# A change to a kernel

A Trainium2 kernel in raw Bass. Each change is traced through the code before it is run; then its result is given, and at the end why.

## The inputs

From the reference program:

~~~python
D_MODEL = 1024
BATCH = 1
SEQ = 1024
DEPTH = 1
DEC_BATCH = 8
DEC_SEQ = 1
PAST_LEN = 4096
PAGE_SIZE = 128
H_A = 4
DK_A = 32
DV_A = 2 * DK_A
W_A = H_A * DV_A
Q_BLOCK = 128
D_LRU = D_MODEL // 2
N_LRU_BLOCKS = 8
LRU_BLOCK = D_LRU // N_LRU_BLOCKS
CONV_W = 4
LRU_C = 8.0
H_C = 4
DH_C = 64
W_C = H_C * DH_C
DIL_PATTERNS = ((128, 1), (512, 4), (2048, 16))
MAX_WINDOW = 2048
D_MIX = W_A + D_LRU + W_C
SPLIT_SIZES = (W_A, W_A, W_A, W_A, D_LRU, D_LRU, W_C, W_C, W_C, W_C)
D_IN = sum(SPLIT_SIZES)
RMS_EPS = 1e-6
kernel_name = "hymba_diffattn_rglru_dilated_step"
_drawn_inputs = setup_inputs
def setup_inputs(seed: int = 0) -> dict:
    key = jax.random.key(seed)
    ks = jax.random.split(key, 26)
    n_pages = PAST_LEN // PAGE_SIZE
    n_used = DEC_BATCH * n_pages
    n_pool = n_used + max(1, n_used // 4)
    w_buf = min(MAX_WINDOW, PAST_LEN)
    page_table = jax.random.permutation(ks[0], n_pool)[:n_used].reshape(DEC_BATCH, n_pages).astype(jnp.int32)
    u = jax.random.uniform(ks[1], (DEPTH, D_LRU), jnp.float32, 0.9, 0.999)
    a0 = u ** (1.0 / LRU_C)
    lru_lambda = jnp.log(a0) - jnp.log1p(-a0)
    return {
        "x_prompt": _normal(ks[2], (BATCH, SEQ, D_MODEL)),
        "x_sample": _normal(ks[3], (DEC_BATCH, DEC_SEQ, D_MODEL)),
        "cache_a_k": _normal(ks[4], (DEPTH, n_pool, PAGE_SIZE, H_A, 2 * DK_A)),
        "cache_a_v": _normal(ks[5], (DEPTH, n_pool, PAGE_SIZE, H_A, DV_A)),
        "state_conv": _normal(ks[6], (DEPTH, DEC_BATCH, CONV_W - 1, D_LRU)),
        "state_lru": _normal(ks[7], (DEPTH, DEC_BATCH, D_LRU), 0.5),
        "cache_c_k": _normal(ks[8], (DEPTH, DEC_BATCH, w_buf, H_C, DH_C)),
        "cache_c_v": _normal(ks[9], (DEPTH, DEC_BATCH, w_buf, H_C, DH_C)),
        "page_table": page_table,
        "ln_pre": 1.0 + _normal(ks[10], (DEPTH, D_MODEL), 0.05),
        "ln_post": 1.0 + _normal(ks[11], (DEPTH, D_MODEL), 0.05),
        "w_in": _normal(ks[12], (DEPTH, D_MODEL, D_IN), D_MODEL ** -0.5),
        "w_out": _normal(ks[13], (DEPTH, D_MIX, D_MODEL), D_MIX ** -0.5),
        "lam_q1": _normal(ks[14], (DEPTH, DK_A), 0.1),
        "lam_k1": _normal(ks[15], (DEPTH, DK_A), 0.1),
        "lam_q2": _normal(ks[16], (DEPTH, DK_A), 0.1),
        "lam_k2": _normal(ks[17], (DEPTH, DK_A), 0.1),
        "subln_g": 1.0 + _normal(ks[18], (DEPTH, DV_A), 0.05),
        "conv_w": _normal(ks[19], (DEPTH, CONV_W, D_LRU), CONV_W ** -0.5),
        "conv_b": _normal(ks[20], (DEPTH, D_LRU), 0.01),
        "w_rgate": _normal(ks[21], (DEPTH, N_LRU_BLOCKS, LRU_BLOCK, LRU_BLOCK), LRU_BLOCK ** -0.5),
        "b_rgate": _normal(ks[22], (DEPTH, D_LRU), 0.01),
        "w_igate": _normal(ks[23], (DEPTH, N_LRU_BLOCKS, LRU_BLOCK, LRU_BLOCK), LRU_BLOCK ** -0.5),
        "b_igate": _normal(ks[24], (DEPTH, D_LRU), 0.01),
        "lru_lambda": lru_lambda,
    }
def setup_inputs(seed=0):
    import zlib
    import numpy as np
    out = dict(_drawn_inputs(seed))
    spreads = {}
    factors = {'lam_q1': 3.442,
     'lam_k1': 8.0,
     'lam_q2': 8.0,
     'lam_k2': 5.517,
     'b_rgate': 22.058,
     'b_igate': 8.0}
    for name, (base, spread) in spreads.items():
        noise = np.random.default_rng([zlib.crc32(name.encode()), seed]).standard_normal(out[name].shape)
        drawn = base * np.exp(spread * noise) if base else spread * noise
        out[name] = __import__('jax').numpy.asarray(drawn.astype(out[name].dtype))
    for name, factor in factors.items():
        out[name] = (out[name] * factor).astype(out[name].dtype)
    return out
~~~

## The kernel

This version passes the check below. Parts that the changes do not touch are left out, as marked.

~~~python
from contextlib import ExitStack
import concourse.bass as bass
from concourse import mybir
P = 128
S = 1024
NB = 8
SW = S + NB
D = 1024
KT = D // P
HA, DKA = 4, 32
HC, DHC = 4, 64
HCA = 2 * HA
W_BR = 256
# ... lines 14 to 24 left out
CW = SW // 3
# ... lines 26 to 31 left out
TILES = [("qa0", 0), ("qa1", 128), ("ka0", 256), ("ka1", 384), ("va0", 512), ("va1", 640),
# ... lines 33 to 36 left out
NAMES = [n for n, _ in TILES]
NT = len(TILES)
TI = {n: t for t, n in enumerate(NAMES)}
# ... lines 40 to 53 left out
assert all(v_step(NCH * b) >= s + 3 for s, b in MAX_AT.items())
PICK_AT = {v_step(NCH * b + NCH - 1) + 4: b for b in range(NB)}
C_STEP = {(13 + b) * KT: b for b in range(NB)}
JOBS = [(8 * 1 + 2, "param", 0, 0), (8 * 1 + 5, "state", 0, 0),
        (8 * 4 + 1, "rows", 0, 0), (8 * 8 + 1, "rows", 1, 0), (8 * 12 + 1, "rows", 2, 0),
        (8 * 16 + 1, "rows", 3, 0), (8 * 16 + 3, "tail", 0, 0)]
for _n in ("ka0", "ka1", "va0", "va1", "vc0", "vc1", "kc0", "kc1"):
    for _h in range(2):
        JOBS.append((8 * (TI[_n] + 1) + 3 + 3 * _h, "turn", _n, _h))
for _s, _b in C_STEP.items():
    JOBS.append((_s + 7, "cpv", _b, 0))
JOBS.sort()
JOB_NO = {(k, a, h): i for i, (_, k, a, h) in enumerate(JOBS)}
JOB_AT = {s: i for i, (s, _, _, _) in enumerate(JOBS)}
TURNS = [j for j in JOBS if j[1] == "turn"]
assert len(JOB_AT) == len(JOBS)
NQ = S // P
UNITS = [(h, q) for h in range(HA + HC) for q in range(NQ)]
# ... lines 72 to 75 left out
for _u in range(-1, NU):
    if _u + 1 < NU:
        ITEMS += [("s", _u + 1, c) for c in range(2 if UNITS[_u + 1][0] < HA else 1)]
# ... lines 79 to 83 left out
NS_BEFORE = [sum(x[0] == "s" for x in ITEMS[:i + 1]) for i in range(len(ITEMS))]
# ... lines 85 to 88 left out
def build(nc, a, o):
    with ExitStack() as ctx:
        def sem(name):
            return ctx.enter_context(nc.semaphore(name))
        top = [0]
        def at(name, shape, dt=F32):
            size = 4
            for n in shape[1:]:
                size *= n
            size = -(-size // 32) * 32
            t = nc.alloc_sbuf_tensor_at(name, shape, dt, offset=top[0])
            top[0] += size
            return t
# ... lines 102 to 104 left out
        top[0] = base
        xh, xl = at("xh", [P, KT, SW], F32R), at("xl", [P, KT, SW], F32R)
        x_end = top[0]
        top[0] = base
# ... lines 109 to 111 left out
        PT = [at(f"PT{i}", [P, NQ, P]) for i in range(2)]
        assert top[0] <= x_end
        top[0] = base
        mh, ml = at("mh", [P, KT, SW], F32R), at("ml", [P, KT, SW], F32R)
        w_base = x_end
        top[0] = w_base
        wraw = [at(f"wraw{i}", [P, KT, P]) for i in range(3)]
        wh = [at(f"wh{i}", [P, KT, P], F32R) for i in range(2)]
        wl = [at(f"wl{i}", [P, KT, P], F32R) for i in range(2)]
        passing = [at(f"passing{i}", [P, SW]) for i in range(3)]
        w_end = top[0]
# ... lines 123 to 136 stand in the diff
        acc = at("acc", [P, W_BR])
        acc_c = at("acc_c", [P, W_BR])
        qrep_c = at("qrep_c", [P, W_BR])
        prow, srow = at("prow", [NB, DL]), at("srow", [4 * NB, DL])
        top[0] -= 4 * 2 * DL
# ... lines 142 to 151 stand in the diff
        xb_base = p_base + 8 * 4 * SW
        nat_base = top[0]
        nat = [at(f"nat{i}", [P, NQ, P]) for i in range(2)]
        p_end = top[0]
        top[0] = xb_base
        xraw = [at(f"xraw{i}", [P, D]) for i in range(3)]
        g_pre = at("g_pre", [P, D])
# ... lines 159 to 165 stand in the diff
        wo_raw = [at(f"wo_raw{i}", [P, D]) for i in range(4)]
# ... lines 167 to 173 stand in the diff
        rows = [at(f"rows{i}", [NB, 4 * P]) for i in range(2)]
        bdiag = at("bdiag", [P, 4, 2, P])
        res_a, res_c = at("res_a", [P, NB, 24]), at("res_c", [P, NB, 12])
# ... lines 177 to 203 left out
        sp = at("sp", [P, 6, 4])
# ... lines 205 to 209 left out
        top[0] -= 4 * 6 * DKA
        w1 = at("w1", [P, 12, 32])
        assert top[0] <= nc.sbuf_usable_end, (top[0], nc.sbuf_usable_end)
        ps = ctx.enter_context(nc.psum_tensor("ps", [P, 8, 512], F32))
        flat = ps[:].rearrange("p b n -> p (b n)")
        JB, RB, VB = 5, 6, 7
        gate_d = dram("gate_d", [len(GATES), P, SW])
        q_d = dram("q_d", [2, NB, W_BR])
        sn_d = dram("sn_d", [2, NB, HCA])
        x_d, xs_d = a["x_prompt"][0], a["x_sample"].rearrange("b t d -> (b t) d")
        w_in = a["w_in"][0].rearrange("(kt p) n -> p kt n", p=P)
        w_out = a["w_out"][0].rearrange("(kt p) n -> kt p n", p=P)
# ... lines 222 to 226 left out
        y_p, y_s = y_p[0], y_s.rearrange("b t d -> (b t) d")
        nat_out = {n: t.rearrange("l b (s p) h d -> p (l b s) (h d)", p=P)
                   for n, t in (("ka", ak_p), ("va", av_p), ("kc", ck_p), ("vc", cv_p))}
# ... lines 230 to 235 stand in the diff
        k_in = [sem(f"k_in{i}") for i in range(2)]
        v_in = [sem(f"v_in{i}") for i in range(3)]
        q_in = [sem(f"q_in{i}") for i in range(2)]
# ... lines 239 to 241 left out
        nat_out_done = [sem(f"nat_out{i}") for i in range(2)]
        rows_out = [sem(f"rows_out{i}") for i in range(2)]
        snat_out = sem("snat_out")
        q_out = sem("q_out")
        gate_out = [sem(f"gate_out{i}") for i in range(3)]
        gate_in = sem("gate_in")
        misc_out = sem("misc_out")
        stack_in = [sem(f"stack_in{i}") for i in range(2)]
        va_in, vc_nat_in = sem("va_in"), sem("vc_nat_in")
        wo_in = [sem(f"wo_in{i}") for i in range(4)]
        res_in = [sem(f"res_in{i}") for i in range(2)]
        gpost_in = sem("gpost_in")
        y_out = [sem(f"y_out{i}") for i in range(2)]
# ... lines 255 to 265 left out
        evac = sem("evac")
        gated = sem("gated")
        job = sem("job")
# ... lines 269 to 276 left out
        kc_used, mxc_done, mc_done = sem("kc_used"), sem("mxc_done"), sem("mc_done")
# ... lines 278 to 280 left out
        split_done = sem("split_done")
# ... lines 282 to 293 left out
        mix_c = sem("mix_c")
# ... lines 295 to 297 left out
        woh_done, wol_done = sem("woh_done"), sem("wol_done")
# ... lines 299 to 302 left out
        X_ORDER = [NQ] + list(range(NQ))
# ... lines 304 to 310 left out
        def gate_no(t, c):
            return 3 * sum(kind(i) == "gate" for i in range(t)) + c + 1
        def slot_of(name):
            return PASSING.index(name) % 3
        def passing_free(eng, name):
            i = PASSING.index(name)
            if i >= 3:
                before = PASSING[i - 3]
                if before[0] == "v":
                    eng.wait_ge(job, JOB_NO["turn", before, 1] + 1)
                else:
                    n = sum(slot_of(g) == slot_of(before) for g in GATES[:GATE_AT[before] + 1])
                    eng.wait_ge(gate_out[slot_of(before)], 16 * n)
# ... lines 324 to 331 stand in the diff
                b = ITEMS[i - 2]
                if b[0] == "s":
                    eng.wait_ge(score_read, SCORE_NO[b] + 1)
# ... lines 335 to 338 left out
        ALL_CHUNKS = 3 * NT
        NGATE = 3 * len(GATES)
        def stage1_over(eng):
            eng.wait_ge(proj, ALL_CHUNKS)
            eng.wait_ge(evac, ALL_CHUNKS)
            eng.wait_ge(gated, NGATE)
            eng.wait_ge(job_out, len(JOBS))
            for i in range(3):
                eng.wait_ge(gate_out[i], 16 * sum(slot_of(g) == i for g in GATES))
# ... lines 348 to 352 left out
        def _(sp):
            n_const = [0]
            def load(dst, src, slow=False):
                sp.dma_start(dst, src, allow_slow_non_contiguous=slow).then_inc(consts_in, 16)
                n_const[0] += 1
            def load_x(i):
# ... lines 359 to 361 left out
                src = x_d[s * P:(s + 1) * P, :] if s < NQ else xs_d
                n = P if s < NQ else NB
                sp.dma_start(xraw[i % 3][0:n, :], src).then_inc(x_in[i % 3], 16)
# ... lines 365 to 381 left out
            for i in range(3, NQ + 1):
                load_x(i)
                if i == 6:
                    sp.wait_ge(early_out, 2)
                    sp.dma_start(q_d[0], rows[1][:, 0:W_BR]).then_inc(q_out, 16)
# ... lines 387 to 408 left out
            assert n_const[0] == NCONST, n_const
# ... lines 410 to 412 left out
            for step in range(PSTEPS + 8):
                t, kt = divmod(step, KT)
                if kt == 0 and 1 <= t and t + 2 < NT:
                    load_w(t + 2)
                ji = JOB_AT.get(step - 1)
                if ji is not None:
                    _, k, arg, h = JOBS[ji]
                    if k == "turn" and h == 1:
# ... lines 421 to 423 left out
                        sp.dma_start(nat_out[arg[:2]][:, :, f:f + P], nat[i][:]).then_inc(nat_out_done[i], 16)
                        turn_no[0] += 1
                    if k == "rows":
                        sp.wait_ge(job_out, ji + 1)
                        r = rows[arg % 2]
                        n = (("qa", "ka"), ("va", "vc"), ("qc", "kc"), None)[arg]
                        if n is None:
                            sp.dma_start(cs[:, 2, :], r[:]).then_inc(rows_out[1], 16)
                        else:
                            for i, m in enumerate(n):
# ... lines 434 to 436 left out
                                sp.dma_start(dst, r[:, i * W_BR:(i + 1) * W_BR]).then_inc(rows_out[arg % 2], 16)
# ... lines 438 to 455 left out
                if b is not None:
                    if b >= 1:
                        sp.wait_ge(kc_used, b)
# ... lines 459 to 461 left out
                    if b >= 2:
                        sp.wait_ge(job, JOB_NO["cpv", b - 2, 0] + 1)
                    for i, r in enumerate(C_ROWS):
                        sp.dma_start(vc[b % 2][:, i, :], ccv[b, r, :]).then_inc(vc_in[b % 2], 16)
                if kt == 1 and t >= 1 and t - 1 < NT and kind(t - 1) == "gate":
                    sp.wait_ge(gated, gate_no(t - 1, 2))
# ... lines 468 to 479 stand in the diff
                    last = UNITS.index((hh - 2, NQ - 1))
                    sp.wait_ge(scored, ITEM_NO["s", last, 1 if hh - 2 < HA else 0] + 1)
                if hh < HA:
                    for c in range(2):
# ... lines 484 to 492 stand in the diff
                    for g in range(2):
# ... lines 494 to 501 stand in the diff
                if q == 1 and h >= 1 and h + 1 < 8:
                    load_stack(h + 1)
                if u == UNITS.index((HA, 2)):
                    sp.wait_ge(stack_in[1], stacked(3))
                    sp.dma_start(v_c[:], nat_out["vc"]).then_inc(vc_nat_in, 16)
                if u - 3 in LRU_AT:
# ... lines 508 to 510 left out
                    sp.dma_start(lr_p[0, 0, f * P:(f + 1) * P].unsqueeze(1), tile_of[f"xb{f}"][:, S - 1:S],
# ... lines 512 to 523 left out
            def load_wo(k):
                if k >= 4:
                    sp.wait_ge(wol_done, k - 3)
# ... lines 527 to 532 stand in the diff
            sp.wait_ge(ml_done, KT + 1)
            def load_res(s):
                if s >= 2:
                    sp.wait_ge(y_add, s - 1)
                src = x_d[s * P:(s + 1) * P, :] if s < NQ else xs_d
                sp.dma_start(x_res[s % 2][0:P if s < NQ else NB, :], src).then_inc(res_in[s % 2], 16)
# ... lines 539 to 544 left out
            for s in range(NQ + 1):
                sp.wait_ge(y_add, s + 1)
                n = P if s < NQ else NB
                dst = y_p[s * P:(s + 1) * P, :] if s < NQ else y_s
                sp.dma_start(dst, y_sb[s % 2][0:n, :]).then_inc(y_out[s % 2], 16)
                if s + 2 <= NQ:
# ... lines 551 to 557 left out
        def _(pool):
# ... lines 559 to 563 left out
            def split_w(t):
# ... lines 565 to 567 left out
                pool.tensor_tensor(wl[t % 2][:], wraw[t % 3][:], wh[t % 2][:].bitcast(F32), ALU.subtract)\
                    .then_inc(wl_done, 1)
            def load_k(n):
# ... lines 571 to 573 left out
                pool.indirect_dma_start(kbuf[n % 2][:].rearrange("p s d -> p (s d)"), None, ck,
                                        bass.IndirectOffsetOnAxis(ap=index[:, b:b + 1], axis=0),
                                        element_offset=c * CH * W_BR).then_inc(k_in[n % 2], 16)
            def load_v(m):
# ... lines 578 to 580 left out
                pool.indirect_dma_start(vbuf[m % 3][:].rearrange("p s d -> p (s d)"), None, cv,
                                        bass.IndirectOffsetOnAxis(ap=index[:, b:b + 1], axis=0),
                                        element_offset=c * CH * W_BR).then_inc(v_in[m % 3], 16)
# ... lines 584 to 600 left out
            split_w(1)
            pool.wait_ge(index_done, 1)
            for n in range(2):
# ... lines 604 to 635 stand in the diff
                pool.wait_ge(y_nrm, s + 1)
                pool.wait_ge(res_in[s % 2], 16 * (s // 2 + 1))
                pool.tensor_tensor(y_sb[s % 2][0:n, :], y_sb[s % 2][0:n, :], x_res[s % 2][0:n, :], ALU.add)\
                    .then_inc(y_add, 1)
        @block.scalar
        def _(act):
# ... lines 642 to 646 left out
            def split_w(t):
# ... lines 648 to 650 left out
                act.activation(wh[t % 2][:], wraw[t % 3][:], ACT.Copy).then_inc(wh_done, 1)
            def x_high(i):
                s = X_ORDER[i]
                w = P if s < NQ else NB
                for h in range(2):
                    u = 2 * i + h
                    act.wait_ge(x_turned, u + 1)
                    src = ps[:, u % 5, 0:4 * w].rearrange("p (k n) -> p k n", n=w)
                    act.activation(xh[:, 4 * h:4 * h + 4, s * P:s * P + w], src, ACT.Copy).then_inc(xh_done, 1)
            act.wait_ge(setup_done, 1)
            for i, s in enumerate(X_ORDER):
                n = P if s < NQ else NB
# ... lines 663 to 668 left out
                act.activation(rstd[0:n, i:i + 1], ss[0:n, i:i + 1], ACT.Sqrt, bias=eps[0:n, 0:1], scale=1.0 / D)\
# ... lines 670 to 674 left out
                if i == 5:
                    act.wait_ge(early, 2)
                    act.activation(us[:, 0:2, :], ps[:, JB, 0:16].rearrange("p (t b) -> p t b", b=NB), ACT.Copy)\
                       .then_inc(early_out, 1)
                if i == 6:
                    act.wait_ge(early, 3)
                    act.activation(rows[1][:, 0:W_BR], ps[0:NB, JB, 0:W_BR], ACT.Copy).then_inc(early_out, 1)
            x_high(NQ)
            def evacuate(t):
# ... lines 684 to 686 left out
                if t in (TI["xb0"], TI["xb1"], TI["xb2"], TI["xb3"]) or (t < 2):
                    act.wait_ge(xl_done, 18)
                for c in range(3):
                    act.wait_ge(proj, 3 * t + c + 1)
                    src = ps[:, bank_of(t, c), 0:CW]
                    ins = act.activation(d[:, c * CW:(c + 1) * CW], src, ACT.Tanh if k == "gate" else ACT.Copy,
                                         scale=0.5 if k == "gate" else 1.0)
                    if c == 2 and k != "gate" and t >= 2:
                        ins = act.activation(us[:, t, :], src[:, CW - NB:CW], ACT.Copy)
                    ins.then_inc(evac, 1)
            turn_no = [0]
            def job_evac(ji):
                _, k, arg, h = JOBS[ji]
                act.wait_ge(job, ji + 1)
                if k == "param":
                    ins = act.activation(pT[:], ps[:, JB, 0:32].rearrange("p (f n) -> p f n", n=8), ACT.Copy)
                elif k == "state":
                    ins = act.activation(sT[:], ps[:, JB, 0:128].rearrange("p (f n) -> p f n", n=32), ACT.Copy)
                elif k == "rows":
# ... lines 706 to 711 left out
                    ins = act.activation(rows[arg % 2][:], ps[0:NB, JB, :], ACT.Copy)
# ... lines 713 to 716 left out
                elif k == "turn":
                    i = turn_no[0] // 2
                    if i >= 2:
                        act.wait_ge(nat_out_done[i % 2], 16 * (i // 2))
# ... lines 721 to 730 left out
            def sample_events(step):
# ... lines 732 to 744 left out
                if step in PICK_AT:
                    b = PICK_AT[step]
                    act.wait_ge(picked, b + 1)
                    act.activation(res_a[:, b, :], ps[:, RB, 0:24], ACT.Copy).then_inc(res_done, 1)
                b = C_STEP.get(step - 3)
                if b is not None:
                    act.wait_ge(subc_done, b + 1)
                    if b >= 2:
                        act.wait_ge(job, JOB_NO["cpv", b - 2, 0] + 1)
# ... lines 754 to 756 left out
                if b is not None:
                    act.wait_ge(picked_c, b + 1)
                    act.activation(res_c[:, b, :], ps[:, RB, 32:44], ACT.Copy).then_inc(res_c_done, 1)
# ... lines 760 to 765 left out
            for step in range(PSTEPS + 8):
                t, kt = divmod(step, KT)
                if kt == 0:
                    if t >= 1:
                        evacuate(t - 1)
                    if 1 <= t and t + 1 < NT:
# ... lines 772 to 786 left out
            def exps(u):
                h, q = UNITS[u]
                w = (q + 1) * P
                for c in range(2 if h < HA else 1):
# ... lines 791 to 798 left out
            def pt_evac(u):
                h, q = UNITS[u]
                for g in range(2 if q >= 4 else 1):
# ... lines 802 to 806 left out
                    act.activation(PT[u % 2][:, 4 * g:4 * g + nb, :],
                                   ps[:, 4 + i % 2, 0:nb * P].rearrange("p (k n) -> p k n", n=P), ACT.Copy)\
                       .then_inc(pt_out, 1)
            def core_evac(u):
# ... lines 811 to 813 left out
                d = tile_of[("qa0", "qa1", "qc0", "qc1")[h // 2]]
                act.wait_ge(split_done, 4 * (h // 2 + 1))
                act.activation(d[r:r + 64, q * P:(q + 1) * P], ps[r:r + 64, RB, 128:256],
                               ACT.Copy).then_inc(core_out, 1)
            def lru_gates(f):
# ... lines 819 to 827 left out
                   .then_inc(lru_a, 1)
                act.wait_ge(lru_a, 3 * f + 1)
                act.activation(TMP[1][:, 0:S], TMP[1][:, 0:S], ACT.Tanh, bias=nc4[:, f:f + 1], scale=nc4[:, f:f + 1])\
# ... lines 831 to 836 stand in the diff
                if 1 <= u <= NU:
                    pt_evac(u - 1)
                if u >= 2:
# ... lines 840 to 869 left out
            for k, n in enumerate(MIX):
                if n[0] == "x":
                    act.wait_ge(lru_mix, k - 1)
                elif n[1] == "a":
                    act.wait_ge(nrm_done, k + 1)
                else:
# ... lines 876 to 882 stand in the diff
            for s in range(NQ + 1):
                n = P if s < NQ else NB
                src = flat[0:n, (s % 3) * D:(s % 3 + 1) * D]
# ... lines 886 to 888 left out
                act.activation(y_sb[s % 2][0:n, :], src, ACT.Square, accum_out=yss[0:n, s:s + 1]).then_inc(y_sq, 1)
                act.wait_ge(y_sq, s + 1)
                act.activation(yrs[0:n, s:s + 1], yss[0:n, s:s + 1], ACT.Sqrt, bias=eps[0:n, 0:1], scale=1.0 / D)\
                   .then_inc(y_rt, 1)
        @block.vector
        def _(dve):
# ... lines 895 to 904 left out
            def x_low(i):
                s = X_ORDER[i]
                w = P if s < NQ else NB
                for h in range(2):
                    u = 2 * i + h
                    dve.wait_ge(xh_done, u + 1)
                    src = ps[:, u % 5, 0:4 * w].rearrange("p (k n) -> p k n", n=w)
                    dve.tensor_tensor(xl[:, 4 * h:4 * h + 4, s * P:s * P + w], src,
                                      xh[:, 4 * h:4 * h + 4, s * P:s * P + w].bitcast(F32), ALU.subtract)\
                       .then_inc(xl_done, 1)
            dve.wait_ge(first_in, 32)
            for i, s in enumerate(X_ORDER):
                n = P if s < NQ else NB
# ... lines 918 to 927 left out
            x_low(NQ)
# ... lines 929 to 932 left out
            link(dve.tensor_tensor(neglam[:], lam2[:, 1:2], lam2[:, 0:1], ALU.subtract))
            dve.tensor_scalar(neglam[:], neglam[:], LAM_INIT, None, ALU.subtract).then_inc(s_dve, 1)
            def gate_chunks(t):
                d = passing[slot_of(NAMES[t])]
                for c in range(3):
                    dve.wait_ge(evac, 3 * t + c + 1)
                    src = ps[:, bank_of(t, c), 0:CW]
                    part = d[:, c * CW:(c + 1) * CW]
                    if c == 2:
                        link(dve.scalar_tensor_tensor(out=us[:, t, :], in0=part[:, CW - NB:CW], scalar=1.0,
                                                      in1=src[:, CW - NB:CW], op0=ALU.add, op1=ALU.mult))
                    dve.scalar_tensor_tensor(out=part, in0=part, scalar=1.0, in1=src, op0=ALU.add, op1=ALU.mult)\
                       .then_inc(gated, 1)
            def new_scores(e):
                w, d = ((HCA, DKA), (HC, DHC))[e]
                dve.wait_ge(job_out, JOB_NO["rows", 2 * e, 0] + 1)
# ... lines 949 to 952 left out
                link(dve.tensor_tensor(tmp, r[:, 0:W_BR], r[:, W_BR:2 * W_BR], ALU.mult))
# ... lines 954 to 976 left out
            def subtract_max(b):
                dve.wait_ge(m_done, b + 1)
                dve.tensor_tensor(sc[b % 2][:], sc[b % 2][:], m_a[:, b, :].unsqueeze(1).to_broadcast([P, PPP, HCA]),
                                  ALU.subtract).then_inc(sub_done, 1)
# ... lines 981 to 984 left out
            def c_scores(b):
# ... lines 986 to 993 left out
                link(dve.tensor_tensor(prod[:, 0:3, :], kc[:], qrep_c[:].unsqueeze(1).to_broadcast([P, 3, W_BR]), ALU.mult))
                dve.tensor_reduce(sc_c[b % 2][:], prod[:, 0:3, :].rearrange("p s (h d) -> p s h d", d=DHC), AX, ALU.add)\
                   .then_inc(kc_used, 1)
                dve.wait_ge(kc_used, b + 1)
                link(dve.tensor_reduce(mx_c[:, b, :], sc_c[b % 2][:].rearrange("p s h -> p h s"), AX, ALU.max))
                dve.tensor_tensor(mx_c[:, b, :], mx_c[:, b, :], sn_c[:, b, :], ALU.max).then_inc(mxc_done, 1)
            def sample_events(step):
# ... lines 1001 to 1013 left out
                if b is not None:
                    dve.wait_ge(mc_done, b + 1)
                    dve.tensor_tensor(sc_c[b % 2][:], sc_c[b % 2][:], m_c[:, b, :].unsqueeze(1).to_broadcast([P, 3, HC]),
                                      ALU.subtract).then_inc(subc_done, 1)
# ... lines 1018 to 1022 left out
            for step in range(PSTEPS + 8):
                t, kt = divmod(step, KT)
                if kt == 0 and 1 <= t and kind(t - 1) == "gate":
# ... lines 1026 to 1031 left out
                if step == 2 * KT - 1:
                    dve.wait_ge(job_out, JOB_NO["param", 0, 0] + 1)
# ... lines 1034 to 1044 left out
                    link(dve.tensor_tensor(sp[:, 4, :], sp[:, 4, :], e, ALU.mult))
                    link(dve.tensor_scalar(sp[:, 5, :], pT[:, :, 7], -1.0, 0.0, ALU.mult, ALU.max))
                    link(dve.tensor_tensor(sp[:, 4, :], sp[:, 4, :], sp[:, 5, :], ALU.add))
# ... lines 1048 to 1058 stand in the diff
                    dve.wait_ge(scored, ITEM_NO[it] + 1)
                    if k >= 2:
                        dve.wait_ge(exped, k - 1)
                    dve.tensor_tensor_reduce(T[k % 2][:, 0:w], score_bank(it)[:, 0:w], mask[:, S - w:S], -scale, 3.0e38,
                                             ALU.add, ALU.min, negmax[:, k % 4:k % 4 + 1]).then_inc(score_read, 1)
            def probs(u):
                h, q = UNITS[u]
                w = (q + 1) * P
                n = 2 if h < HA else 1
# ... lines 1068 to 1071 left out
                if h < HA:
# ... lines 1073 to 1077 left out
            def conv(f):
                x, y = tile_of[f"xb{f}"], TMP[0]
# ... lines 1080 to 1092 left out
            for u in range(NU + 1):
# ... lines 1094 to 1102 left out
                if u - 2 in LRU_AT:
                    f = LRU_AT[u - 2]
                    dve.wait_ge(lru_a, 3 * f + 3)
                    dve.scalar_tensor_tensor(out=TMP[1][:, 0:S], in0=tile_of[f"xb{f}"][:, 0:S], scalar=1.0,
# ... lines 1107 to 1113 left out
                    dve.tensor_tensor_scan(tile_of[f"xb{f}"][:, 0:S], TMP[3][:, 0:S], TMP[2][:, 0:S], 0.0,
                                           ALU.mult, ALU.add).then_inc(lru_h, 1)
                if u - 5 in LRU_AT:
                    f = LRU_AT[u - 5]
                    h = tile_of[f"xb{f}"]
# ... lines 1119 to 1122 left out
                if u in NORM_AT:
                    p = NORM_AT[u]
                    t = tile_of[f"qa{p}"]
                    dve.wait_ge(core_out, 2 * NQ * (p + 1))
# ... lines 1127 to 1130 left out
                if u - 4 in NORM_AT:
                    p = NORM_AT[u - 4]
                    t = tile_of[f"qa{p}"]
# ... lines 1134 to 1143 left out
            dve.tensor_tensor(m_a[:], sn_a[:], m_a[:], ALU.subtract).then_inc(s_dve, 1)
# ... lines 1145 to 1218 left out
            for p in range(2):
# ... lines 1220 to 1223 left out
                dve.scalar_tensor_tensor(out=t[:, 0:S], in0=t[:, 0:S], scalar=0.5, in1=TMP[p][:, 0:S],
                                         op0=ALU.mult, op1=ALU.mult).then_inc(mix_c, 1)
            for k, n in enumerate(MIX):
                dve.wait_ge(mh_done, k + 1)
                if k == 6:
                    dve.wait_ge(mix_c, 2)
                dve.tensor_tensor(ml[:, k, NB:SW], tile_of[n][:, 0:S], mh[:, k, NB:SW].bitcast(F32), ALU.subtract)\
                   .then_inc(ml_done, 1)
            dve.wait_ge(mh_done, KT + 1)
            dve.wait_ge(smix, 1)
            dve.tensor_tensor(ml[:, :, 0:NB], mix, mh[:, :, 0:NB].bitcast(F32), ALU.subtract).then_inc(ml_done, 1)
            dve.wait_ge(gpost_in, 16)
            for s in range(NQ + 1):
                n = P if s < NQ else NB
                src = flat[0:n, (s % 3) * D:(s % 3 + 1) * D]
# ... lines 1239 to 1243 left out
        def _(pe):
# ... lines 1245 to 1274 left out
            def job_pe(ji):
# ... lines 1276 to 1284 left out
                elif k == "rows":
                    pe.wait_ge(evac, 3 * (4 * arg + 4))
# ... lines 1287 to 1291 left out
                elif k == "turn":
                    t = TI[arg]
                    pe.wait_ge(evac, 3 * (t + 1))
# ... lines 1295 to 1297 left out
                elif k == "cpv":
# ... lines 1299 to 1301 left out
                    for i in range(3):
                        ins = pe.matmul(ps[32 * i:32 * i + HC, JB, 0:W_BR], ex_c[b % 2][:, i, :], vc[b % 2][:, i, :],
                                        start=True, stop=True)
                ins.then_inc(job, 1)
# ... lines 1306 to 1310 left out
            def pick_c(b):
                pe.wait_ge(job_out, JOB_NO["cpv", b, 0] + 1)
# ... lines 1313 to 1326 left out
            def sample_events(step):
                m = V_AT.get(step)
                if m is not None:
# ... lines 1330 to 1335 left out
                    for i in range(CH):
                        o_ = ps[32 * i:32 * i + HCA, VB, 0:W_BR]
# ... lines 1338 to 1345 left out
            for step in range(PSTEPS):
                t, kt = divmod(step, KT)
                if kt == 0:
# ... lines 1349 to 1351 left out
                for c in range(3):
                    if kt == 0 and 3 * t + c >= 5:
# ... lines 1354 to 1356 left out
                        else:
                            pe.wait_ge(evac, 3 * bt + bc + 1)
                    pr = ps[:, bank_of(t, c), 0:CW]
                    cols = slice(c * CW, (c + 1) * CW)
                    pe.matmul(pr, wh[t % 2][:, kt, :], xh[:, kt, cols], start=(kt == 0), stop=False)
                    pe.matmul(pr, wh[t % 2][:, kt, :], xl[:, kt, cols], start=False, stop=False)
                    ins = pe.matmul(pr, wl[t % 2][:, kt, :], xh[:, kt, cols], start=False, stop=(kt == KT - 1))
                    if kt == KT - 1:
# ... lines 1365 to 1368 left out
                    job_pe(ji)
            stage1_over(pe)
            def scores(u):
# ... lines 1372 to 1378 stand in the diff
                    keep_free(pe, it)
                    out = score_bank(it)
                    for k0 in range(0, w, 512):
                        k1 = min(w, k0 + 512)
                        if h < HA:
                            ins = pe.matmul(out[:, k0:k1], sl[2 * c][:, q * P:(q + 1) * P], sl[2 * c + 1][:, k0:k1],
                                            start=True, stop=True)
                        else:
                            pe.matmul(out[:, k0:k1], sl[0][:, q * P:(q + 1) * P], sl[1][:, k0:k1], start=True, stop=False)
                            ins = pe.matmul(out[:, k0:k1], sl[0][:, q * P:(q + 1) * P], sl[2][:, k0:k1],
# ... lines 1389 to 1401 left out
            def attend(u):
# ... lines 1403 to 1407 left out
                if u == 0:
                    pe.wait_ge(va_in, 16)
                if h == HA and q == 0:
                    pe.wait_ge(vc_nat_in, 16)
                v = v_a if h < HA else v_c
# ... lines 1413 to 1455 left out
            pe.wait_ge(ml_done, KT + 1)
            pe.wait_ge(core_out, NU)
            pe.wait_ge(s_act, 8)
            for s in range(NQ + 1):
                cols = slice(NB + s * P, NB + (s + 1) * P) if s < NQ else slice(0, P)
                if s >= 3:
                    pe.wait_ge(y_nrm, s - 2)
                for k in range(KT):
                    if s == 0:
                        pe.wait_ge(wol_done, k + 1)
# ... lines 1466 to 1474 stand in the diff
        "conv_w", "conv_b", "w_rgate", "b_rgate", "w_igate", "b_igate", "lru_lambda"]
_OUTS = [(1, S, D), (NB, 1, D), (1, 1, S, HA, 64), (1, 1, S, HA, 64), (1, NB, 1, HA, 64), (1, NB, 1, HA, 64),
         (1, 1, 3, DL), (1, NB, 3, DL), (1, 1, DL), (1, NB, DL), (1, 1, S, HC, DHC), (1, 1, S, HC, DHC),
         (1, NB, 1, HC, DHC), (1, NB, 1, HC, DHC)]
def _constants():
    import numpy as np
    i, j = np.arange(P)[:, None], np.arange(P)[None, :]
    mask_a = np.zeros((P, S), np.float32)
    mask_a[:, S - P:] = np.where(j <= i, 0.0, NEG)
    mask_c = np.zeros((P, S), np.float32)
    for b in range(NQ):
        dist = P * (NQ - 1 - b) + i - j
        count = sum(((dist >= 0) & (dist <= win) & (dist % dil == 0)).astype(int)
                    for win, dil in ((128, 1), (512, 4), (2048, 16)))
        mask_c[:, b * P:(b + 1) * P] = np.where(count > 0, np.log(np.maximum(count, 1)) / SCALE_C, NEG)
# ... lines 1490 to 1496 left out
    return {"c_ident": np.eye(P, dtype=np.float32), "c_bones": np.where(i // 64 == j // 64, 1.0 / 64, 0.0).astype(np.float32),
            "c_sel": sel, "c_mask_a": mask_a, "c_mask_c": mask_c.astype(np.float32),
# ... lines 1499 to 1513 left out
~~~

## The check

Each version is built for the chip and then run in the instruction-level simulator with its race detector on. The run must end, and the outputs must be finite and agree with the reference within bounds. A version can fail by a data race, a semaphore race, a deadlock, NaN or inf, wrong values, a read of memory that it has not written, or a refusal by the build. The simulator fills memory that was never written with NaN and refuses most reads of bytes that still belong to an earlier tile. The race detector takes semaphore waits and drains, with what follows from them, as order. Queue order serves between TensorE's matmuls and transposes, except in the row-tile case below; on another engine it does not order a compute instruction's write after an earlier compute instruction's read, whatever the distance. It also counts as data races, when nothing orders them, two engines on one PSUM bank and 32-partition quadrant, reads included; two matmuls from different row tiles of one tiling mode into one bank and quadrant; and two Pool instructions in which different Q7 cores both read or both write the same 16 partitions, the cores being counted from each operand's start partition. A wait on an engine's compute instruction covers its earlier compute instructions. Most reads of SBUF or PSUM bytes last written under another tensor's name are refused, padding included.

## Change 1, to the kernel above

~~~diff
--- before.py
+++ after.py
@@ -123,14 +123,16 @@
         top[0] = w_base
         mask_a, mask_c = at("mask_a", [P, S]), at("mask_c", [P, S])
         TMP = [at(f"TMP{i}", [P, SW]) for i in range(4)]
-        split_base = top[0]
-        QH, QL = at("QH", [P, S], F32R), at("QL", [P, S], F32R)
-        KH, KL = at("KH", [P, S], F32R), at("KL", [P, S], F32R)
+        v_base = top[0]
+        v_a = at("v_a", [P, NQ, W_BR])
+        wo = [at("wo0", [P, 2, D], F32R)]
         w_end = max(w_end, top[0])
         top[0] = w_end
+        s_base = top[0]
         kbuf = [at(f"kbuf{i}", [P, CH, W_BR]) for i in range(2)]
         vbuf = [at(f"vbuf{i}", [P, CH, W_BR]) for i in range(3)]
         prod = at("prod", [P, CH, W_BR])
+        s_mid = top[0]
         sc = [at(f"sc{i}", [P, PPP, HCA]) for i in range(2)]
         ex = [at(f"ex{i}", [P, PPP, HCA]) for i in range(2)]
         qrep = [at(f"qrep{i}", [P, W_BR]) for i in range(2)]
@@ -142,10 +144,18 @@
         kc = at("kc", [P, 3, W_BR])
         vc = [at(f"vc{i}", [P, 3, W_BR]) for i in range(2)]
         s_end = top[0]
-        top[0] = s_end - 2 * 4 * KT * D
-        assert top[0] >= split_base - 2 * 4 * SW - 64, (top[0], split_base)
-        woh, wol = at("woh", [P, KT, D], F32R), at("wol", [P, KT, D], F32R)
-        assert top[0] <= s_end
+        top[0] = s_base
+        wo += [at(f"wo{k}", [P, 2, D], F32R) for k in (1, 2, 3)]
+        assert top[0] == s_mid
+        wo.append(at("wo4", [P, 2, D], F32R))
+        k_base = s_end - 2 * 4 * S
+        assert top[0] <= k_base - 2048
+        top[0] = k_base
+        KH, KL = at("KH", [P, S], F32R), at("KL", [P, S], F32R)
+        top[0] = v_base
+        wo.append(at("wo5", [P, 2, D], F32R))
+        top[0] = k_base
+        wo.append(at("wo6", [P, 2, D], F32R))
         top[0] = s_end
         p_base = top[0]
         tile_of = {n: at(n, [P, SW]) for n in KEPT}
@@ -159,7 +169,10 @@
         top[0] = nat_base
         xn = [at(f"xn{i}", [P, D]) for i in range(2)]
         top[0] = nat_base
-        v_a = at("v_a", [P, NQ, W_BR])
+        QH, QL = at("QH", [P, S], F32R), at("QL", [P, S], F32R)
+        assert top[0] <= p_end
+        top[0] = nat_base
+        wo.append(at("wo7", [P, 2, D], F32R))
         top[0] = p_base + 4 * 4 * SW
         v_c = at("v_c", [P, NQ, W_BR])
         top[0] = p_base + 4 * 4 * SW
@@ -167,7 +180,7 @@
         top[0] = xb_base
         y_sb = [at(f"y_sb{i}", [P, D]) for i in range(2)]
         x_res = [at(f"x_res{i}", [P, D]) for i in range(2)]
-        top[0] = nat_base
+        top[0] = v_base - 4 * SW
         g_post = at("g_post", [P, D])
         top[0] = p_end
         us = at("us", [P, NT, NB])
@@ -230,6 +243,7 @@
         row_out = {n: t.rearrange("l b t h d -> (l b t) (h d)")
                    for n, t in (("ka", ak_s), ("va", av_s), ("kc", ck_s), ("vc", cv_s))}
         consts_in = sem("consts_in")
+        mask_in = sem("mask_in")
         late_in = sem("late_in")
         x_in = [sem(f"x_in{i}") for i in range(3)]
         w_landed = [sem(f"w_in{i}") for i in range(3)]
@@ -324,8 +338,9 @@
         def dest(t):
             n = NAMES[t]
             return tile_of[n] if n in tile_of else passing[slot_of(n)]
+        FIRST = 2 * P
         def stacked(hh):
-            return 16 * sum(16 if x < HA else 6 for x in range(hh % 2, hh + 1, 2))
+            return 16 * (sum(16 if x < HA else 6 for x in range(hh % 2, hh + 1, 2)) + (16 if hh % 2 == 0 else 0))
         def keep_free(eng, it):
             i = ITEM_NO[it]
             if i >= 2:
@@ -468,12 +483,7 @@
                     i = slot_of(NAMES[t - 1])
                     sp.dma_start(gate_d[GATE_AT[NAMES[t - 1]]], passing[i][:]).then_inc(gate_out[i], 16)
             stage1_over(sp)
-            sp.dma_start(mask_a[:], a["c_mask_a"]).then_inc(late_in, 16)
-            sp.dma_start(mask_c[:], a["c_mask_c"]).then_inc(late_in, 16)
-            for i in range(2):
-                sp.wait_ge(nat_out_done[i], 16 * 4)
-            sp.dma_start(v_a[:], nat_out["va"]).then_inc(va_in, 16)
-            def load_stack(hh):
+            def load_stack(hh, c0=0, c1=S):
                 sl = stack[hh % 2]
                 sp.wait_ge(split_done, 4 * (hh // 2 + 1))
                 if hh >= 2:
@@ -484,9 +494,9 @@
                         r = 64 * (hh % 2) + 32 * c
                         for g in range(4):
                             q, k = (QH, QL)[g % 2], (KH, KL)[g // 2]
-                            sp.dma_start(sl[2 * c][32 * g:32 * g + 32, :].bitcast(F32), q[r:r + 32, :].bitcast(F32))\
+                            sp.dma_start(sl[2 * c][32 * g:32 * g + 32, c0:c1].bitcast(F32), q[r:r + 32, c0:c1].bitcast(F32))\
                               .then_inc(stack_in[hh % 2], 16)
-                            sp.dma_start(sl[2 * c + 1][32 * g:32 * g + 32, :].bitcast(F32), k[r:r + 32, :].bitcast(F32))\
+                            sp.dma_start(sl[2 * c + 1][32 * g:32 * g + 32, c0:c1].bitcast(F32), k[r:r + 32, c0:c1].bitcast(F32))\
                               .then_inc(stack_in[hh % 2], 16)
                 else:
                     r = 64 * (hh % 2)
@@ -494,8 +504,11 @@
                         for d, s_ in ((0, (QH, QL)[g]), (1, KH), (2, KL)):
                             sp.dma_start(sl[d][64 * g:64 * g + 64, :].bitcast(F32), s_[r:r + 64, :].bitcast(F32))\
                               .then_inc(stack_in[hh % 2], 16)
-            load_stack(0)
+            load_stack(0, 0, FIRST)
+            sp.dma_start(mask_a[:], a["c_mask_a"]).then_inc(mask_in, 16)
+            load_stack(0, FIRST, S)
             load_stack(1)
+            sp.dma_start(mask_c[:], a["c_mask_c"]).then_inc(late_in, 16)
             n_gate = 0
             for u in range(NU + 1):
                 h, q = UNITS[u] if u < NU else (8, 0)
@@ -527,6 +540,7 @@
                 sp.dma_start(wo_raw[k % 4][:], w_out[k]).then_inc(wo_in[k % 4], 16)
             for k in range(4):
                 load_wo(k)
+            sp.wait_ge(mix_c, 2)
             sp.dma_start(g_post[:], a["ln_post"][0].partition_broadcast(P)).then_inc(gpost_in, 16)
             for k in range(4, KT):
                 load_wo(k)
@@ -604,32 +618,40 @@
                 load_k(n)
             for m in range(3):
                 load_v(m)
+            def split_pair(p, i):
+                if i == 0:
+                    if p == 0:
+                        for j in range(2):
+                            pool.wait_ge(nat_out_done[j], 16 * 4)
+                        pool.wait_ge(evac, 3 * (TI["ka0"] + 1))
+                        pool.wait_ge(kc_used, NB)
+                        pool.wait_ge(job, JOB_NO["cpv", NB - 1, 0] + 1)
+                    else:
+                        for j in range(2):
+                            pool.wait_ge(stack_in[j], stacked(2 * (p - 1) + j))
+                src = tile_of[(("qa0", "qa1", "qc0", "qc1"), ("ka0", "ka1", "kc0", "kc1"))[i // 2][p]][:, 0:S]
+                high, low = ((QH, QL), (KH, KL))[i // 2]
+                if i % 2 == 0:
+                    pool.tensor_copy(high[:], src).then_inc(split_done, 1)
+                else:
+                    pool.wait_ge(split_done, 4 * p + i)
+                    pool.tensor_tensor(low[:], src, high[:].bitcast(F32), ALU.subtract).then_inc(split_done, 1)
             for step in range(PSTEPS):
                 t, kt = divmod(step, KT)
                 if kt == 0 and 1 <= t and t + 1 < NT:
                     split_w(t + 1)
                 sample_events(step)
-            stage1_over(pool)
-            def split_pair(p):
-                if p >= 1:
-                    for i in range(2):
-                        pool.wait_ge(stack_in[i], stacked(2 * (p - 1) + i))
-                q, k = tile_of[("qa0", "qa1", "qc0", "qc1")[p]], tile_of[("ka0", "ka1", "kc0", "kc1")[p]]
-                pool.tensor_copy(QH[:], q[:, 0:S]).then_inc(split_done, 1)
-                pool.tensor_copy(KH[:], k[:, 0:S]).then_inc(split_done, 1)
-                pool.wait_ge(split_done, 4 * p + 2)
-                pool.tensor_tensor(QL[:], q[:, 0:S], QH[:].bitcast(F32), ALU.subtract).then_inc(split_done, 1)
-                pool.tensor_tensor(KL[:], k[:, 0:S], KH[:].bitcast(F32), ALU.subtract).then_inc(split_done, 1)
-            split_pair(0)
+                if t >= NT - 2 and kt % 4 == 3:
+                    split_pair(0, 2 * (t - NT + 2) + kt // 4)
             for u in range(NU):
                 h, q = UNITS[u]
-                if q == 4 and h in (0, 2, 4):
-                    split_pair(h // 2 + 1)
+                if 4 <= q and h in (0, 2, 4):
+                    split_pair(h // 2 + 1, q - 4)
                 sample_events(PSTEPS + 2 * u)
                 sample_events(PSTEPS + 2 * u + 1)
             for k in range(KT):
                 pool.wait_ge(woh_done, k + 1)
-                pool.tensor_tensor(wol[:, k, :], wo_raw[k % 4][:], woh[:, k, :].bitcast(F32), ALU.subtract)\
+                pool.tensor_tensor(wo[k][:, 1, :], wo_raw[k % 4][:], wo[k][:, 0, :].bitcast(F32), ALU.subtract)\
                     .then_inc(wol_done, 1)
             for s in range(NQ + 1):
                 n = P if s < NQ else NB
@@ -831,6 +853,9 @@
                    .then_inc(lru_a, 1)
                 act.activation(tile_of[f"xb{f}"][:, 0:S], TMP[3][:, 0:S], ACT.Square).then_inc(lru_a, 1)
             stage1_over(act)
+            for i in range(2):
+                act.wait_ge(nat_out_done[i], 16 * 4)
+            act.dma_start(v_a[:], nat_out["va"]).then_inc(va_in, 16)
             for u in range(NU + 2):
                 if u < NU:
                     exps(u)
@@ -876,7 +901,7 @@
                     act.wait_ge(mix_c, k - 5)
                 act.activation(mh[:, k, NB:SW], tile_of[n][:, 0:S], ACT.Copy).then_inc(mh_done, 1)
                 act.wait_ge(wo_in[k % 4], 16 * (k // 4 + 1))
-                act.activation(woh[:, k, :], wo_raw[k % 4][:], ACT.Copy).then_inc(woh_done, 1)
+                act.activation(wo[k][:, 0, :], wo_raw[k % 4][:], ACT.Copy).then_inc(woh_done, 1)
             act.wait_ge(smix, 1)
             act.activation(mh[:, :, 0:NB], w1[:, 6:8, :].rearrange("p a (k b) -> p (a k) b", b=NB), ACT.Copy)\
                .then_inc(mh_done, 1)
@@ -1048,11 +1073,13 @@
                     dve.tensor_scalar(c4[:], sp[:, 4, :], -4.0, None, ALU.mult)
                     link(dve.tensor_scalar(nc4[:], sp[:, 4, :], 4.0, None, ALU.mult))
             stage1_over(dve)
-            dve.wait_ge(late_in, 32)
+            dve.wait_ge(mask_in, 16)
             def mask_scores(u):
                 h, q = UNITS[u]
                 w = (q + 1) * P
                 scale, mask = (SCALE_A, mask_a) if h < HA else (SCALE_C, mask_c)
+                if h == HA and q == 0:
+                    dve.wait_ge(late_in, 16)
                 for c in range(2 if h < HA else 1):
                     it = ("s", u, c)
                     k = SCORE_NO[it]
@@ -1372,7 +1399,9 @@
                 h, q = UNITS[u]
                 w = (q + 1) * P
                 sl = stack[h % 2]
-                if q == 0:
+                if u == 0:
+                    pe.wait_ge(stack_in[0], 16 * 16)
+                if u == FIRST // P or (q == 0 and h >= 1):
                     pe.wait_ge(stack_in[h % 2], stacked(h))
                 for c in range(2 if h < HA else 1):
                     it = ("s", u, c)
@@ -1466,9 +1495,9 @@
                     for n in range(2):
                         out = flat[:, (s % 3) * D + n * 512:(s % 3) * D + (n + 1) * 512]
                         w_ = slice(n * 512, (n + 1) * 512)
-                        pe.matmul(out, mh[:, k, cols], woh[:, k, w_], start=(k == 0), stop=False)
-                        pe.matmul(out, mh[:, k, cols], wol[:, k, w_], start=False, stop=False)
-                        ins = pe.matmul(out, ml[:, k, cols], woh[:, k, w_], start=False, stop=(k == KT - 1))
+                        pe.matmul(out, mh[:, k, cols], wo[k][:, 0, w_], start=(k == 0), stop=False)
+                        pe.matmul(out, mh[:, k, cols], wo[k][:, 1, w_], start=False, stop=False)
+                        ins = pe.matmul(out, ml[:, k, cols], wo[k][:, 0, w_], start=False, stop=(k == KT - 1))
                 ins.then_inc(y_done, 1)
 _INS = ["x_prompt", "x_sample", "cache_a_k", "cache_a_v", "state_conv", "state_lru", "cache_c_k", "cache_c_v",
         "page_table", "ln_pre", "ln_post", "w_in", "w_out", "lam_q1", "lam_k1", "lam_q2", "lam_k2", "subln_g",
~~~

### Trace

1. The diff in its order.
 - Layout: QH/QL/KH/KL leave the area after `TMP`. `v_a` and `wo0` take it, `wo1`..`wo7` replace `woh`/`wol`, KH/KL go to `k_base`, QH/QL to `nat_base`, and `g_post` onto `TMP[3]`.
 - Semaphores: new `mask_in`; `stacked` gains 16 DMAs for even heads.
 - SP: mask and `v_a` loads move, `load_stack` takes a column range, stack 0 is loaded in two parts, and `g_post` waits on `mix_c`.
 - Pool: `split_pair(p, i)` runs in quarters, the first four inside stage 1, and `stage1_over(pool)` goes.
 - ACT: issues the `v_a` load and writes `wo[k][:, 0, :]`.
 - DVE: waits on `mask_in`, and on `late_in` at head 4.
 - PE: `u == 0` waits on 256, `u == 2` on the full stack; the final matmuls read `wo[k]`.

2. Bytes after `w_base`. Masks take 8192 and four TMP of 4128 take 16512, so `v_base` is 24704. `v_a` ends at 32896 and `wo0` at 41088. The stage 1 set is 12288 + 8192 + 8192 + 12384 = 41056, less than 41088, and QH, QL, KH and KL ended at 41088 before the change, so `w_end` does not move. `wo1`..`wo3` need 24576, and kbuf, vbuf and prod are six buffers of CH*1024; with CH = 4 (the matmul places `32 * i` for `range(CH)`) that is 24576 and `assert top[0] == s_mid` holds. Taking PPP as 32 (4096/128; its line is left out), sc, ex, qrep, acc and acc_c fill 8192, qrep_c ends at 9216, and kc and two vc end at 18432. Then `k_base` is 10240 and `wo4` ends at 8192 = 10240 - 2048. That assert holds with equality.

3. Can the early split overwrite live bytes? NT = 3072/128 = 24. Pool reaches part 0 at step 179 (t=22, kt=3), then parts 1, 2, 3 at 183, 187, 191. QH and QL lie on nat0 and nat1; `pool.wait_ge(nat_out_done[j], 16 * 4)` covers 8 output DMAs, four per slot. KH and KL lie on part of kc and on vc; `kc_used` at 8 and the cpv job of b=7 cover their readers. `evac` at 9 covers qa0 and ka0. The bytes are free.

4. Can Pool's wait at 179 deadlock? The last `split_w`, for t=23, runs at step 176. The rows jobs put kc1 at tile 11 or lower, so its last turn is at step 102 or earlier; cpv for b=7 is at 160 + 7 = 167. Nothing waited for needs a later Pool instruction in the printed lines. It closes.

5. The removed `stage1_over(pool)`: pairs 1 to 3 read qa1, ka1 and later tiles. Part 0 of each waits on `stack_in`, whose DMAs SP issued after its own `stage1_over(sp)`, which waits for every `evac`. Within a pair, `pool.wait_ge(split_done, 4 * p + i)` orders each high before its low. Parts 0..3 at q = 4..7 give four increments per pair, matching `4 * (hh // 2 + 1)`.

6. `v_a` lies over wl1, passing0 and the start of passing1. ACT passes `stage1_over(act)` and both `nat_out_done` at 64 before the DMA, so PE's weight reads, gate stores and the DRAM write of va are over. A DMA from ACT is legal. PE waits `va_in` at 16.

7. `g_post` on `TMP[3]`: the last printed user is the LRU scan on DVE, in order before `mix_c` at 2. That wait needs nothing from `load_wo(4)` onward, since DVE signals `mix_c` before the MIX loop. It closes.

8. The `wo` tiles over sample buffers, v_a, KH/KL and QH/QL: ACT writes them after its attention loop. Its `core_evac` follows PE's last attend and scores, which followed the stack DMAs; its `picked` and `picked_c` waits follow the sample matmuls. Pool writes the second half after `woh_done`. PE waits `wol_done` k+1, so both halves are written under their own names before the read.

9. The masks: DVE waits `mask_in` at 16 with one DMA on it. At head 4 it waits `late_in` at 16, again one DMA in the printed lines. Both waits take a full count.

10. Stack 0 in two parts. `load_stack(0, 0, FIRST)` issues 2 * 4 * 2 = 16 DMAs, each `.then_inc(stack_in[hh % 2], 16)`: 256 in all. Next comes the `mask_a` DMA, on another semaphore. Then `load_stack(0, FIRST, S)` issues 16 more on the same `stack_in[0]`, up to 512. In that second call SP meets only `sp.wait_ge(split_done, 4)`, already met; `if hh >= 2` skips the `scored` wait. Nothing makes the second part wait for the first.

11. Does another line separate the counts? PE at u=0 has `pe.wait_ge(stack_in[0], 16 * 16)`. By then up to 32 DMAs can be in flight on that semaphore. The Trainium skill (DMA: Bandwidth & Descriptors) states that completion is not FIFO per issuing engine, and that with two DMAs in flight on one semaphore the later one's early engine completions can fill the count before the earlier has landed. So 256 can be reached with, say, 15 full DMAs of the first part and 16 engine increments of the second. PE would then read `sl[...][:, 0:128]` while one 32-row group is still landing. The `mask_a` DMA between the parts orders nothing.

12. The other waits on `stack_in[0]`. At u=2 PE waits `stacked(0)` = 16 * (16 + 16) = 512, the total then issued. Stack 2 comes only at h=1, q=1, after `split_done` 8, which itself needs Pool's wait on 512. For hh=2 the sum is 16 * (32 + 16) = 768, the true total. The odd semaphore stays at 256, 512 and so on. Only the wait at 256 is partial. Columns agree: u=0 and u=1 read at most 256 = FIRST.

13. Weighing. Layout, early split, moved `v_a` and weight tiles close on printed waits. The one open place is the wait at 256 on a semaphore that a second, unordered batch of DMAs also raises. It stands on every schedule, because SP issues the second batch without a wait. The unordered read of the stack columns is its consequence and would rank after it. The forecast is a semaphore race at PE's first score; it would escape only if completions were taken as queue-ordered.

Verdict before the run: it fails with a semaphore race (chance of passing: 12 in 100).

### Result

The version failed with a semaphore race.

~~~text
SemaphoreRace: PE (I-7011) waits for semaphore $133 stack_in0 >= 256, which can be met by SP (I-433) (incremented it to 16), SP (I-434) (incremented it to 32), SP (I-435) (incremented it to 48), SP (I-436) (incremented it to 64), SP (I-437) (incremented it to 80), SP (I-438) (incremented it to 96), SP (I-439) (incremented it to 112), SP (I-440) (incremented it to 128), SP (I-441) (incremented it to 144), SP (I-442) (incremented it to 160), SP (I-443) (incremented it to 176), SP (I-444) (incremented it to 192), SP (I-445) (incremented it to 208), SP (I-446) (incremented it to 224), SP (I-447) (incremented it to 240), SP (I-448) (incremented it to 256) and also by SP (I-436) (incremented it to 64), SP (I-437) (incremented it to 80), SP (I-438) (incremented it to 96), SP (I-439) (incremented it to 112), SP (I-440) (incremented it to 128), SP (I-441) (incremented it to 144), SP (I-442) (incr
~~~

## Trying a fix

Step 11 found it: PE (I-7011) is the `u == 0` wait for `stack_in0 >= 256`. SP I-433 to I-448 are the first part's sixteen DMAs; the alternative set, starting at I-436, is cut. The second part needs its own semaphore, awaited by PE and Pool.

~~~diff
--- before.py
+++ after.py
@@ -262,4 +262,5 @@
         misc_out = sem("misc_out")
         stack_in = [sem(f"stack_in{i}") for i in range(2)]
+        stack_rest = sem("stack_rest")
         va_in, vc_nat_in = sem("va_in"), sem("vc_nat_in")
         wo_in = [sem(f"wo_in{i}") for i in range(4)]
@@ -341,5 +342,5 @@
         FIRST = 2 * P
         def stacked(hh):
-            return 16 * (sum(16 if x < HA else 6 for x in range(hh % 2, hh + 1, 2)) + (16 if hh % 2 == 0 else 0))
+            return 16 * sum(16 if x < HA else 6 for x in range(hh % 2, hh + 1, 2))
         def keep_free(eng, it):
             i = ITEM_NO[it]
@@ -485,4 +486,5 @@
             stage1_over(sp)
             def load_stack(hh, c0=0, c1=S):
+                landed = stack_rest if c0 else stack_in[hh % 2]
                 sl = stack[hh % 2]
                 sp.wait_ge(split_done, 4 * (hh // 2 + 1))
@@ -496,7 +498,7 @@
                             q, k = (QH, QL)[g % 2], (KH, KL)[g // 2]
                             sp.dma_start(sl[2 * c][32 * g:32 * g + 32, c0:c1].bitcast(F32), q[r:r + 32, c0:c1].bitcast(F32))\
-                              .then_inc(stack_in[hh % 2], 16)
+                              .then_inc(landed, 16)
                             sp.dma_start(sl[2 * c + 1][32 * g:32 * g + 32, c0:c1].bitcast(F32), k[r:r + 32, c0:c1].bitcast(F32))\
-                              .then_inc(stack_in[hh % 2], 16)
+                              .then_inc(landed, 16)
                 else:
                     r = 64 * (hh % 2)
@@ -630,4 +632,5 @@
                         for j in range(2):
                             pool.wait_ge(stack_in[j], stacked(2 * (p - 1) + j))
+                        pool.wait_ge(stack_rest, 16 * 16)
                 src = tile_of[(("qa0", "qa1", "qc0", "qc1"), ("ka0", "ka1", "kc0", "kc1"))[i // 2][p]][:, 0:S]
                 high, low = ((QH, QL), (KH, KL))[i // 2]
@@ -1400,7 +1403,7 @@
                 w = (q + 1) * P
                 sl = stack[h % 2]
-                if u == 0:
-                    pe.wait_ge(stack_in[0], 16 * 16)
-                if u == FIRST // P or (q == 0 and h >= 1):
+                if u == FIRST // P:
+                    pe.wait_ge(stack_rest, 16 * 16)
+                if q == 0:
                     pe.wait_ge(stack_in[h % 2], stacked(h))
                 for c in range(2 if h < HA else 1):
~~~

Each part now counts 256 on its own semaphore. Stack 2 raises `stack_in[0]` only after `split_done` 8 and head 0's last score, hence after the waits of Pool and PE at 256. Pool's extra wait keeps the second part's reads of QH to KL ahead of pair 1. `stacked(2)` becomes 512, the true total. The remaining risk is a fault that this race hid, for instance a sample buffer under `wo4` still in use in left-out lines. Chance of passing: 77 in 100.

The patched version passed the check.

The run bears out the cause: with each part on its own semaphore the check passes; the patched version was not run on a chip. The patch cures the fault: PE's waits at 256 and 512 on `stack_in[0]`, and those of PE and Pool on `stack_rest`, take full totals. It gives up nothing of the change; PE still starts after the first part. Pool repeats its satisfied `stack_rest` wait for pairs 2 and 3. No run tested the Pool hunk alone.

## Why change 1 failed

The deciding rule is in the message, a wait that different increments can meet, and in the Trainium skill's DMA page, which step 11 cites. A later increment on the same semaphore is safe when it is ordered after the wait, or after the increments that the wait counted; the second part was ordered after neither.

Before the change `load_stack(0)` was one batch of 16 DMAs, and PE's first wait took its whole total. The next batch on that semaphore, stack 2, followed head 0's last score. By the DMA page a chip could be harmed too, PE reading stack columns still landing (not run).

The trace in hindsight. The forecast was right. Steps 10 and 11 decided it, and both hold: the 15 full DMAs plus 16 engine increments in step 11 do make 256, and step 12's 512 and 768 recount. Steps 2 to 9 rest partly on left-out lines, step 2 also on taking `PPP` as 32 and `CH` as 4. The result confirms the doubt about the 256 wait; the patched version keeps the early split, the layout and the moved `v_a` load, so within the check those doubts close as well.

To carry over. When a batch of DMAs is cut in two so that a consumer may start after the first part, check that every later DMA on the semaphore of that partial wait is ordered after the wait or after the increments that it counts, and that whoever reuses the source is ordered after both parts.
